# A change to a kernel

A Trainium2 kernel in Tile for eight cores. Each change is traced through the code before it is run; then its result is given, and at the end why.

## The inputs

From the reference program:

~~~python
D_MODEL = 1024
BATCH = 1
SEQ = 512
DEPTH = 1
ATTN_HEADS = 8
HEAD_DIM = 64
ATTN_WIDTH = ATTN_HEADS * HEAD_DIM
IDX_HEADS = 8
IDX_DIM = 64
TOPK_MAX = 256
Q_BLOCK = 128
POOL_WINDOWS = (2, 4, 8, 16)
POOL_GROUPS = len(POOL_WINDOWS)
POOL_WIDTH = D_MODEL - ATTN_WIDTH
POOL_GROUP_DIM = POOL_WIDTH // POOL_GROUPS
REL_BUCKETS = 32
REL_MAX_DIST = 128
N_GROUPS = 4
EXPERTS_PER_GROUP = 8
N_EXPERTS = N_GROUPS * EXPERTS_PER_GROUP
TOP_K_INNER = 2
D_EXPERT = 256
LN_EPS = 1e-5
DEEPNORM_ALPHA = (2 * DEPTH) ** 0.25
DEEPNORM_BETA = (8 * DEPTH) ** -0.25
Q_OFF = 0
K_OFF = Q_OFF + ATTN_WIDTH
V_OFF = K_OFF + ATTN_WIDTH
IQ_OFF = V_OFF + ATTN_WIDTH
IK_OFF = IQ_OFF + IDX_HEADS * IDX_DIM
IW_OFF = IK_OFF + IDX_DIM
P_OFF = IW_OFF + IDX_HEADS
IN_WIDTH = P_OFF + POOL_WIDTH
kernel_name = 'hybrid_dsa_pool_hmoe_deepnorm'
_drawn_inputs = setup_float32
def setup_float32(seed: int = 0) -> dict:
    key = jax.random.key(0)
    ks = jax.random.split(key, 17)
    nrm = lambda k, shape, s: jax.random.normal(k, shape, jnp.float32) * s
    col_scale = jnp.ones((IN_WIDTH,), jnp.float32).at[V_OFF:IQ_OFF].set(DEEPNORM_BETA)
    return {
        'x': nrm(ks[0], (BATCH, SEQ, D_MODEL), 1.0),
        'w_in': nrm(ks[1], (DEPTH, D_MODEL, IN_WIDTH), D_MODEL ** -0.5) * col_scale,
        'w_pool': nrm(ks[2], (DEPTH, POOL_GROUPS, POOL_GROUP_DIM, POOL_GROUP_DIM), POOL_GROUP_DIM ** -0.5),
        'pool_scale': 1.0 + nrm(ks[3], (DEPTH, POOL_WIDTH), 0.05),
        'w_out': nrm(ks[4], (DEPTH, D_MODEL, D_MODEL), D_MODEL ** -0.5) * DEEPNORM_BETA,
        'rel_bias': nrm(ks[5], (REL_BUCKETS, ATTN_HEADS), 0.5),
        'ln1_g': 1.0 + nrm(ks[6], (DEPTH, D_MODEL), 0.05),
        'ln1_b': nrm(ks[7], (DEPTH, D_MODEL), 0.02),
        'w_r1': nrm(ks[8], (DEPTH, D_MODEL, N_GROUPS), D_MODEL ** -0.5),
        'b_r1': nrm(ks[9], (DEPTH, N_GROUPS), 0.01),
        'w_r2': nrm(ks[10], (DEPTH, D_MODEL, N_EXPERTS), D_MODEL ** -0.5),
        'b_r2': nrm(ks[11], (DEPTH, N_EXPERTS), 0.01),
        'w_gate': nrm(ks[12], (DEPTH, N_EXPERTS, D_MODEL, D_EXPERT), D_MODEL ** -0.5),
        'w_up': nrm(ks[13], (DEPTH, N_EXPERTS, D_MODEL, D_EXPERT), D_MODEL ** -0.5),
        'w_down': nrm(ks[14], (DEPTH, N_EXPERTS, D_EXPERT, D_MODEL), D_EXPERT ** -0.5) * DEEPNORM_BETA,
        'ln2_g': 1.0 + nrm(ks[15], (DEPTH, D_MODEL), 0.05),
        'ln2_b': nrm(ks[16], (DEPTH, D_MODEL), 0.02),
    }
def setup_float32(seed=0):
    import zlib
    import numpy as np
    out = dict(_drawn_inputs(seed))
    spreads = {}
    factors = {'pool_scale': 3.225, 'rel_bias': 2.778, 'b_r1': 29.891, 'b_r2': 8.0, 'ln2_b': 2.861}
    for name, (base, spread) in spreads.items():
        noise = np.random.default_rng([zlib.crc32(name.encode()), seed]).standard_normal(out[name].shape)
        drawn = base * np.exp(spread * noise) if base else spread * noise
        out[name] = __import__('jax').numpy.asarray(drawn.astype(out[name].dtype))
    for name, factor in factors.items():
        out[name] = (out[name] * factor).astype(out[name].dtype)
    return out
def setup_inputs():
    return {k: jnp.asarray(v).astype(jnp.bfloat16) for k, v in setup_float32(0).items()}
~~~

## The kernel

This version passes the check below.

~~~python
import math
from statistics import NormalDist
import ml_dtypes
import numpy as np
import concourse.bass as bass
from concourse import mybir
F = mybir.ActivationFunctionType
A = mybir.AluOpType
X = mybir.AxisListType.X
BF = mybir.dt.bfloat16
F32 = mybir.dt.float32
U32 = mybir.dt.uint32
I32 = mybir.dt.int32
ENG = mybir.EngineType
NEG = -1.0e30
LOW = -(2.0 ** 127)
ALPHA = 2.0 ** 0.25
EPS = 1e-5
GROUP = [list(range(8))]
CAP = 64
NIT = 4
def input_shard_spec():
    c = ("core_a", "core_b", "hbm")
    return {
        "x": (None, c, None),
        "w_gate": (None, c, None, None),
        "w_up": (None, c, None, None),
        "w_down": (None, c, None, None),
    }
def _rel_bucket(n):
    n = np.maximum(n, 0)
    nf = np.maximum(n, 1).astype(np.float32)
    large = 16 + (np.log(nf / np.float32(16)) / np.float32(math.log(8.0)) * np.float32(16)).astype(np.int32)
    large = np.minimum(large, 31)
    return np.where(n < 16, n, large)
def _consts():
    bf = ml_dtypes.bfloat16
    ident = np.eye(128, dtype=np.float32)
    jrev = np.zeros((128, 128), np.float32)
    dup = np.zeros((128, 128), np.float32)
    for a in range(2):
        for i in range(64):
            jrev[a * 64 + 63 - i, a * 64 + i] = 1.0
            dup[a * 64 + i, i] = dup[a * 64 + i, 64 + i] = 1.0
    strict = np.triu(np.ones((128, 128), np.float32), 1)
    iota = np.tile(np.arange(64, dtype=np.float32), (128, 1))
    strict -= 4096.0 * ident
    quad = np.tile(np.eye(32, dtype=np.float32), (4, 4)) / 1024.0
    cbf = np.concatenate([jrev, strict, quad], axis=1).astype(bf)
    thr = np.tile(np.arange(1, 9, dtype=np.float32) * CAP, (128, 1))
    cf = np.concatenate([iota - 4096.0, thr], axis=1)
    m = np.arange(1024)
    dist = 511 - m
    oh = np.zeros((33, 1024), np.float32)
    b = _rel_bucket(dist)
    for i in range(1024):
        oh[b[i] if dist[i] >= 0 else 32, i] = 1.0
    band = np.zeros((8, 128, 3, 128), np.float32)
    caus = np.zeros((8, 128, 512), np.float32)
    row = np.zeros((8, 128, 26), np.float32)
    nd = NormalDist()
    for r in range(8):
        w = (2, 4, 8, 16)[r // 2]
        for o in range(128):
            for kind in range(3):
                cnt = min(o + 1, w) if kind == 0 else w
                for s in range(o - cnt + 1, o + 1):
                    if kind < 2 and s >= 0:
                        band[r, s, kind, o] += 1.0 / cnt
                    if kind == 2 and s < 0:
                        band[r, 128 + s, kind, o] += 1.0 / cnt
                if kind < 2:
                    band[r, o, kind, o] -= 1.0
        for i in range(128):
            q = 64 * r + i % 64
            caus[r, i, q + 1:] = NEG
            n = q + 1
            row[r, i, 10:26] = np.arange(16)
            if n <= 128:
                row[r, i, 0:4] = (0.0, 0.0, -1.0e29, n)
            else:
                row[r, i, 0:4] = (1.0, nd.inv_cdf(1.0 - 124.0 / n), 0.0, 128.0)
                z = nd.inv_cdf(1.0 - 124.0 / n)
                row[r, i, 4:4 + NIT] = 0.8 * 0.75 ** np.arange(NIT) / (n * nd.pdf(z))
    return (np.concatenate([ident, dup], axis=1).astype(bf), cbf, cf.astype(np.float32), oh.astype(bf), band.reshape(8, 128, 384).astype(bf),
            caus.astype(bf), row)
def kernel(tc, ins, outs):
    nc = tc.nc
    PE, V, S, G = nc.tensor, nc.vector, nc.scalar, nc.gpsimd
    id_np, cbf_np, cf_np, oh_np, band_np, caus_np, row_np = _consts()
    id_d = nc.inline_tensor(id_np, name="id_const")
    cbf_d = nc.inline_tensor(cbf_np, name="cbf_const")
    cf_d = nc.inline_tensor(cf_np, name="cf_const")
    oh_d = nc.inline_tensor(oh_np, name="oh_const")
    band_d = nc.inline_tensor(band_np, name="band_const")
    caus_d = nc.inline_tensor(caus_np, name="caus_const")
    row_d = nc.inline_tensor(row_np, name="row_const")
    tab_d = nc.dram_tensor("tab_scratch", [8, 1024], BF)
    win = ins["w_in"][0].rearrange("(k p) n -> p k n", p=128)
    wout = ins["w_out"][0].rearrange("(k p) n -> p k n", p=128)
    xs_in = ins["x"][0]
    out = outs[0][0]
    with tc.sbuf_pool(name="s", bufs=1) as sp, tc.psum_pool(name="p", bufs=1) as pp, tc.manual_schedule(
        engines={ENG.PE, ENG.Activation, ENG.DVE, ENG.SP}
    ):
        def sb(name, shape, dt=BF, tag=None):
            return sp.tile(shape, dt, name=name, tag=tag or name)
        def ps(shape, dt=F32, tag="b"):
            return pp.tile(shape, dt, name="bank", tag=tag, bufs={"b": 3, "L": 4, "w": 1}[tag])
        wz = sb("wz", [128, 512])
        V.memset(wz[:], 0.0)
        p_warm = ps([128, 512], tag="w")
        def warm(n, w=256):
            for _ in range(n * 512 // w):
                PE.matmul(p_warm[:, 0:w], lhsT=wz[:, 0:128], rhs=wz[:, 0:w], start=True, stop=True)
        warm(7, 128)
        xin = sb("xin", [64, 1024])
        idd = sb("idd", [128, 256])
        ident = idd[:, 0:128]
        dup = idd[:, 128:256]
        w_ik = sb("w_ik", [128, 8, 72])
        w_iq = sb("w_iq", [128, 8, 512])
        cbf = sb("cbf", [128, 384])
        cf = sb("cf", [128, 72], F32)
        ohc = sb("ohc", [33, 1024])
        rbx = sb("rbx", [33, 8])
        wk = sb("wk", [128, 8, 128])
        wq = sb("wq", [128, 8, 64])
        wvu = sb("wvu", [128, 8, 2, 64])
        caus = sb("caus", [128, 512])
        row = sb("row", [128, 26], F32)
        band = sb("band", [128, 3, 128])
        bias = sb("bias", [128, 4, 512])
        w_o = sb("w_o", [128, 8, 1024])
        xr = sb("xr", [128, 512])
        wpl = sb("wpl", [64, 8, 128])
        pscale = sb("pscale", [128, 4])
        wr = sb("wr", [128, 2, 4, 40])
        wr1 = sb("wr1", [128, 2, 4, 4])
        wr2 = sb("wr2", [128, 2, 4, 32])
        br = sb("br", [1, 40])
        gb = sb("gb", [128, 2, 512])
        gq = sb("gq", [128, 2, 256])
        wgu = sb("wgu", [128, 4, 2, 8, 256])
        wd = sb("wd", [128, 4, 2, 1024])
        loads = []
        def load(o, i, depth=3):
            d = nc.sync.dma_start(out=o, in_=i, allow_slow_non_contiguous=True)
            if len(loads) >= depth:
                tc.add_manual_dep(
                    d.ins, loads[-depth].ins.name,
                    mybir.DependencyInfo(mybir.DependencyClass.Sync, mybir.DependencyReason.DATA),
                    reason="bounded queue depth",
                )
            loads.append(d)
            return d
        V.memset(rbx[:], NEG)
        nc.sync.dma_start(out=xin[:], in_=xs_in[:, :])
        S.dma_start(out=idd[:], in_=id_d[:, :])
        load(w_ik[:], win[:, :, 2048:2120])
        load(w_iq[:, :, 0:256], win[:, :, 1536:1792])
        load(w_iq[:, :, 256:512], win[:, :, 1792:2048])
        S.dma_start(out=ohc[:], in_=oh_d[:, :])
        S.dma_start(out=rbx[0:32, :], in_=ins["rel_bias"][:, :])
        S.preload_act_table(F.Exp)
        pid = nc.sync.partition_id()
        load(caus[:], caus_d[bass.ds(pid, 1), :, :].rearrange("o p f -> (o p) f"))
        load(row[:], row_d[bass.ds(pid, 1), :, :].rearrange("o p f -> (o p) f"))
        pr2 = (pid // 2) * 128
        load(wk[:], win[:, :, bass.ds(pr2 + 512, 128)])
        load(wq[:], win[:, :, bass.ds(pid * 64, 64)])
        load(wvu[:, :, 0, :], win[:, :, bass.ds(pid * 64 + 1024, 64)])
        load(wvu[:, :, 1, :], win[:, :, bass.ds(pid * 64 + 2120, 64)])
        jrev = cbf[:, 0:128]
        strict = cbf[:, 128:256]
        iota = cf[:, 0:64]
        thr = cf[:, 64:72]
        ones = sb("ones", [128, 128])
        onesf = sb("onesf", [1, 128], F32)
        pairm = sb("pairm", [128, 128], F32)
        quadm = sb("quadm", [128, 128], F32)
        G.memset(ones[:], 1.0)
        G.memset(onesf[:], 1.0)
        pidP = PE.partition_id()
        onec = sb("onec", [128, 1], F32)
        V.memset(onec[:], 1.0)
        halfc = sb("halfc", [128, 1], F32)
        V.memset(halfc[:], 0.5)
        nhalf = sb("nhalf", [128, 1], F32)
        V.memset(nhalf[:], -0.5)
        qblk = sb("qblk", [128, 4, 128])
        iqblk = sb("iqblk", [128, 4, 128])
        G.memset(iqblk[:], 0.0)
        G.memset(qblk[:], 0.0)
        epsr = sb("epsr", [1, 2], F32)
        V.memset(epsr[:], 0.0)
        V.memset(epsr[:, 1:2], EPS)
        top2 = sb("top2", [64, 8], F32)
        V.memset(top2[:], 3.0e38)
        V.memset(br[:], NEG)
        V.memset(wr[:], 0.0)
        xd = sb("xd", [128, 8, 2, 64])
        p_x = ps([128, 8, 64], BF)
        for k in range(8):
            PE.transpose(p_x[:, k, :], xin[:, k * 128:(k + 1) * 128], ident[0:64, 0:64])
        V.tensor_copy(xd[:, :, 0, :], p_x[:])
        S.activation(xd[:, :, 1, :], p_x[:], F.Copy)
        ikT = sb("ikT", [128, 64])
        xA = sb("xA", [128, 8, 512])
        ikA = sb("ikA", [128, 512])
        ks = sb("ks", [128, 256])
        kA = sb("kA", [128, 8, 256])
        qs = sb("qs", [64, 512])
        qA = sb("qA", [64, 8, 64])
        vs = sb("vs", [128, 4, 64])
        us = sb("us", [128, 4, 64])
        vA = sb("vA", [128, 8, 256])
        pls = sb("pls", [64, 512])
        plA = sb("plA", [64, 8, 64])
        with tc.collective(
            replica_groups=GROUP, shared_outs=[ikA[:], xA[:], kA[:], qA[:], vA[:], plA[:]], sems=6
        ) as cc:
            s_ik, s_x, s_k, s_q, s_v, s_pl = cc.sems
            p_ik = ps([128, 64])
            for a in range(2):
                for k in range(8):
                    PE.matmul(p_ik[a * 64:a * 64 + 64, :], lhsT=w_ik[:, k, 0:64], rhs=xd[:, k, 0, :], start=(k == 0), stop=(k == 7))
            V.tensor_copy(ikT[:], p_ik[:])
            i1 = cc.remote_dma_broadcast_einops(ikA[:].rearrange("p (r f) -> p r f", r=8), ikT[:], remote_sem=s_ik, repeat="R p f -> S p R f")
            i2 = cc.remote_dma_broadcast_einops(
                xA[:].rearrange("p k (r f) -> p k r f", r=8), xd[:, :, 0, :], remote_sem=s_x, repeat="R p k f -> S p k R f")
            def iq_half(h):
                p_iq = ps([128, 2, 64], tag="L")
                for j in (2 * h, 2 * h + 1):
                    for k in range(8):
                        PE.matmul(p_iq[:, j - 2 * h, :], lhsT=w_iq[:, k, j * 128:(j + 1) * 128], rhs=xd[:, k, 0, :], start=(k == 0), stop=(k == 7))
                jj = slice(2 * h, 2 * h + 2)
                S.activation(iqblk[0:64, jj, 0:64], p_iq[0:64], F.Copy)
                V.tensor_copy(iqblk[64:128, jj, 64:128], p_iq[64:128])
            iq_half(0)
            p_iw = ps([128, 8])
            for k in range(8):
                PE.matmul(p_iw[:], lhsT=xd[:, k, :, :].rearrange("p a f -> p (a f)"), rhs=w_ik[:, k, 64:72], start=(k == 0), stop=(k == 7))
            iw = sb("iw", [128, 4], F32)
            for a in range(2):
                pr = slice(a * 64, a * 64 + 64)
                V.tensor_copy(iw[pr, :], p_iw[pr, :].rearrange("p (j a) -> p a j", a=2)[:, a, :])
            wdiag = sb("wdiag", [128, 4, 128])
            V.tensor_tensor(wdiag[:], dup.unsqueeze(1).to_broadcast([128, 4, 128]), iw[:].unsqueeze(2).to_broadcast([128, 4, 128]), op=A.mult)
            warm(2)
            iq_half(1)
            cc.wait_inc(s_ik, i1, acquire=[ikA[:]])
            relu = sb("relu", [128, 4, 512])
            for j in range(4):
                p_d = ps([128, 512], tag="L")
                PE.matmul(p_d[:], lhsT=iqblk[:, j, :], rhs=ikA[:], start=True, stop=True)
                if j % 2:
                    V.tensor_scalar(relu[:, j, :], p_d[:], 0.0, None, op0=A.max)
                else:
                    S.activation(relu[:, j, :], p_d[:], F.Relu)
            tab = sb("tab", [8, 1024])
            for hf in range(2):
                p_t = ps([8, 512])
                PE.matmul(p_t[:], lhsT=rbx[:], rhs=ohc[:, hf * 512:(hf + 1) * 512], start=True, stop=True)
                S.activation(tab[:, hf * 512:(hf + 1) * 512], p_t[:], F.Copy)
            S.dma_start(out=tab_d[:, :], in_=tab[:])
            off = 448 - pid * 64
            def toep(head0, nh, step):
                base = tab_d[head0:head0 + 1, bass.ds(off, 512)]
                return bass.AP(tensor=base.tensor, offset=base.offset, ap=[[1, 64], [step * 1024, nh], [1, 512]])
            wo_k = [4, 5, 6, 7, 0, 1, 2, 3]
            def wo_load(n):
                for _ in range(n):
                    k = wo_k.pop(0)
                    load(w_o[:, k, :], wout[:, k, :])
            wo_load(1)
            for a in range(2):
                load(bias[a * 64:(a + 1) * 64, :, :], toep(a, 4, 2))
            nc.sync.dma_start(out=band[:].rearrange("p a b -> p (a b)"), in_=band_d[bass.ds(pid, 1), :, :].rearrange("o p f -> (o p) f"))
            nc.sync.dma_start(out=wpl[:], in_=ins["w_pool"][0].rearrange("g (a c) d -> c (g a) d", a=2))
            nc.sync.dma_start(out=pscale[:], in_=ins["pool_scale"][0].rearrange("(g d) -> d g", d=128), allow_slow_non_contiguous=True)
            nc.sync.dma_start(out=cbf[:], in_=cbf_d[:, :])
            p_s = ps([128, 512])
            for j in range(4):
                PE.matmul(p_s[:], lhsT=wdiag[:, j, :], rhs=relu[:, j, :], start=(j == 0), stop=False, skip_group_check=True)
            st6 = sb("st6", [128, 6], F32)
            mv = sb("mv", [128, 2], F32)
            sig = sb("sig", [128, 1], F32)
            t = sb("t", [128, 1], F32)
            dn = sb("dn", [128, NIT], F32)
            V.bn_stats(st6[:], p_s[:])
            V.bn_aggr(mv[:], st6[:])
            G.tensor_tensor(sig[:], mv[:, 1:2], halfc[:], op=A.pow)
            G.tensor_scalar(pairm[:], dup, 1.0 / 1024.0, None, op0=A.mult)
            V.scalar_tensor_tensor(t[:], mv[:, 0:1], row[:, 0:1], row[:, 2:3], op0=A.mult, op1=A.add)
            cc.wait_inc(s_x, i2, acquire=[xA[:]])
            tok4 = (pidP % 2) * 256
            PE.matmul(p_s[:], lhsT=ident, rhs=caus[:], start=False, stop=True, skip_group_check=True)
            xb = sb("xb", [128, 512])
            S.activation(xb[:], p_s[:], F.Copy)
            p_k = ps([128, 256], tag="L")
            for k in range(8):
                PE.matmul(p_k[:], lhsT=wk[:, k, :], rhs=xA[:, k, bass.ds(tok4, 256)], start=(k == 0), stop=(k == 7))
            S.activation(ks[:], p_k[:], F.Copy)
            i3 = cc.remote_dma_broadcast_einops(kA[:], ks[:], remote_sem=s_k, repeat="R p f -> S p R f")
            p_q = ps([64, 512], tag="L")
            for k in range(8):
                PE.matmul(p_q[:], lhsT=wq[:, k, :], rhs=xA[:, k, :], start=(k == 0), stop=(k == 7))
            S.activation(qs[:], p_q[:], F.Copy, scale=0.125)
            i3q = cc.remote_dma_broadcast_einops(qA[:], qs[:], remote_sem=s_q, rearrange="R p (S f) -> S p R f")
            p_vu = ps([128, 4, 128])
            for tt in range(4):
                for k in range(8):
                    PE.matmul(p_vu[:, tt, :], lhsT=xA[:, k, tt * 128:(tt + 1) * 128], rhs=wvu[:, k, :, :].rearrange("p a f -> p (a f)"), start=(k == 0), stop=(k == 7))
            vs_done = S.activation(vs[:], p_vu[:, :, 0:64], F.Copy)
            S.activation(us[:], p_vu[:, :, 64:128], F.Copy)
            warm(3)
            i4 = cc.remote_dma_broadcast_einops(vA[:], vs[:].rearrange("p t f -> p (t f)"), remote_sem=s_v, repeat="R p f -> S p R f")
            def gated(d, gate):
                tc.add_manual_dep(
                    d.ins, gate.ins.name,
                    mybir.DependencyInfo(mybir.DependencyClass.Sync, mybir.DependencyReason.DATA),
                    reason="exchange first",
                )
            def gated_wo(n, gate):
                n0 = len(loads)
                wo_load(n)
                gated(loads[n0], gate)
            junk = sb("junk", [128, 512])
            cnt = sb("cnt", [128, NIT + 1], F32)
            tm = sb("tm", [128, 1], F32)
            V.scalar_tensor_tensor(t[:], sig[:], row[:, 1:2], t[:], op0=A.mult, op1=A.add)
            V.tensor_scalar(dn[:], row[:, 4:4 + NIT], sig[:], None, op0=A.mult)
            for n in range(NIT):
                c = cnt[:, n:n + 1]
                V.tensor_scalar(junk[:], xb[:], t[:], 0.0, op0=A.is_ge, op1=A.add, accum_out=c)
                V.scalar_tensor_tensor(tm[:], dn[:, n:n + 1], -121.0, t[:], op0=A.mult, op1=A.add)
                V.scalar_tensor_tensor(t[:], c, dn[:, n:n + 1], tm[:], op0=A.mult, op1=A.add)
            ind = sb("ind", [128, 512], F32)
            m = sb("m", [128, 1], F32)
            c = cnt[:, NIT:NIT + 1]
            y = sb("y", [128, 512], F32)
            pen = sb("pen", [128, 16], F32)
            v8 = sb("v8", [128, 16], F32)
            v8b = sb("v8b", [128, 16], F32)
            mb = sb("mb", [128, 512])
            bad = sb("bad", [128, 2], F32)
            V.tensor_scalar(ind[:], p_s[:], t[:], 0.0, op0=A.is_ge, op1=A.add, accum_out=c)
            V.scalar_tensor_tensor(y[:], ind[:], LOW, p_s[:], op0=A.mult, op1=A.add)
            V.tensor_tensor(m[:], row[:, 3:4], c, op=A.subtract)
            V.max(v8[:, 0:8], y[:])
            V.tensor_scalar(pen[:], row[:, 10:26], m[:], LOW, op0=A.is_ge, op1=A.mult)
            V.tensor_scalar(bad[:, 0:1], m[:], 16.5, None, op0=A.is_gt)
            V.scalar_tensor_tensor(v8b[:, 0:8], v8[:, 0:8], LOW / 2, pen[:, 0:8], op0=A.max, op1=A.add)
            V.scalar_tensor_tensor(bad[:, 1:2], m[:], -0.5, bad[:, 0:1], op0=A.is_lt, op1=A.add)
            p_fl = ps([1, 1])
            PE.matmul(p_fl[:], lhsT=bad[:, 1:2], rhs=onec[:], start=True, stop=True)
            fl = sb("fl", [1, 1], I32)
            S.activation(fl[:], p_fl[:], F.Copy)
            V.match_replace(ind[:], v8b[:, 0:8], y[:], LOW)
            V.max(v8[:, 8:16], ind[:])
            V.scalar_tensor_tensor(v8b[:, 8:16], v8[:, 8:16], LOW / 2, pen[:, 8:16], op0=A.max, op1=A.add)
            V.match_replace(y[:], v8b[:, 8:16], ind[:], LOW)
            fv = nc.values_load(fl[0:1, 0:1], engines=(ENG.DVE,), min_val=0, max_val=128)
            V.tensor_scalar(mb[:], y[:], -1.0e38, NEG, op0=A.is_gt, op1=A.mult)
            p_pl = ps([64, 4, 128])
            for o in range(4):
                PE.matmul(p_pl[:, o, :], lhsT=us[:, o, :], rhs=band[:, 0 if o == 0 else 1, :], start=True, stop=(o == 0))
                if o:
                    PE.matmul(p_pl[:, o, :], lhsT=us[:, o - 1, :], rhs=band[:, 2, :], start=False, stop=True)
            pls_done = S.activation(pls[:], p_pl[:].rearrange("p a b -> p (a b)"), F.Copy)
            i5 = cc.remote_dma_broadcast_einops(plA[:], pls[:], remote_sem=s_pl, rearrange="R p (S f) -> S p R f")
            def small(o, i):
                nc.sync.dma_start(out=o, in_=i, allow_slow_non_contiguous=True)
            def spread(j, n):
                base = ins[n][0:1, :]
                if j < 2:
                    small(gb[:, j, :], bass.AP(tensor=base.tensor, offset=base.offset, ap=[[512, 2], [0, 64], [1, 512]]))
                else:
                    small(gq[:, j - 2, :], bass.AP(tensor=base.tensor, offset=base.offset, ap=[[256, 4], [0, 32], [1, 256]]))
            wo_load(2)
            gated_wo(1, pls_done)
            small(cf[:], cf_d[:, :])
            small(br[:, 0:4], ins["b_r1"][:, :])
            small(br[:, 8:40], ins["b_r2"][:, :])
            wo_load(1)
            small(xr[0:64, :], xs_in[:, 0:512])
            wo_load(1)
            small(xr[64:128, :], xs_in[:, 512:1024])
            wo_load(1)
            spread(0, "ln1_g")
            wo_load(1)
            spread(1, "ln1_b")
            moe_loads = []
            for e in range(4):
                for m, n in ((0, "w_gate"), (1, "w_up")):
                    src = ins[n][0][e].rearrange("(k p) n -> p k n", p=128)
                    for h in range(2):
                        moe_loads.append((wgu[:, e, m, 4 * h:4 * h + 4], src[:, 4 * h:4 * h + 4]))
            for h in range(2):
                for e in range(4):
                    src = ins["w_down"][0][e].rearrange("(k p) n -> p k n", p=128)
                    moe_loads.append((wd[:, e, :, h * 512:(h + 1) * 512], src[:, :, h * 512:(h + 1) * 512]))
            def moe_load(n, gate=None):
                for _ in range(n):
                    d = load(*moe_loads.pop(0), depth=4)
                    if gate is not None:
                        gated(d, gate)
            moe_load(1)
            small(wr1[:], ins["w_r1"][0].rearrange("(h p k) n -> p h k n", h=2, k=4))
            moe_load(1)
            small(wr2[:], ins["w_r2"][0].rearrange("(h p k) n -> p h k n", h=2, k=4))
            moe_load(1)
            spread(2, "ln2_g")
            moe_load(1)
            spread(3, "ln2_b")
            moe_load(4)
            p_l = [ps([128, 512], tag="L") for _ in range(4)]
            for j in range(4):
                PE.matmul(p_l[j][:], lhsT=jrev, rhs=bias[:, j, :], start=True, stop=False, skip_group_check=True)
            cc.wait_inc(s_k, i3, acquire=[kA[:]])
            cc.wait_inc(s_q, i3q, acquire=[qA[:]])
            for a in range(2):
                pr = slice(a * 64, a * 64 + 64)
                S.activation(qblk[pr, :, a * 64:a * 64 + 64], qA[:].rearrange("p (j a) f -> p a j f", a=2)[:, a], F.Copy)
            for j in range(4):
                PE.matmul(p_l[j][:], lhsT=qblk[:, j, :], rhs=kA[:, 2 * j:2 * j + 2, :].rearrange("p t f -> p (t f)"), start=False, stop=True, skip_group_check=True)
            cc.wait_inc(s_v, i4, acquire=[vA[:]])
            cc.wait_inc(s_pl, i5, acquire=[plA[:]])
        catT = sb("catT", [128, 8, 64])
        with tc.If(fv > 0):
            m8 = sb("m8", [128, 8], F32)
            V.tensor_copy(y[:], p_s[:])
            with tc.tile_critical(name="topk"):
                with V.Fori(0, 16):
                    V.max(m8[:], y[:])
                    V.match_replace(y[:], m8[:], y[:], LOW)
            V.tensor_scalar(mb[:], y[:], -1.0e38, NEG, op0=A.is_gt, op1=A.mult)
        lg = sb("lg", [128, 4, 512], F32)
        P = sb("P", [128, 4, 512])
        nmax = sb("nmax", [128, 4], F32)
        den = sb("den", [128, 4], F32)
        rden = sb("rden", [128, 4], F32)
        dg = sb("dg", [128, 4, 128])
        PT = sb("PT", [128, 4, 4, 128])
        def soft1(j):
            V.tensor_tensor_reduce(lg[:, j, :], p_l[j][:], mb[:], -1.0, 3.0e38, A.add, A.min, nmax[:, j:j + 1])
            S.activation(P[:, j, :], lg[:, j, :], F.Exp, scale=-1.0, bias=nmax[:, j:j + 1], accum_out=den[:, j:j + 1])
        def soft2(*js):
            for j in js:
                V.reciprocal(rden[:, j:j + 1], den[:, j:j + 1])
            for j in js:
                V.tensor_scalar(dg[:, j, :], ident, rden[:, j:j + 1], None, op0=A.mult)
        def trans(j):
            p_t = ps([128, 4, 128], tag="L")
            for tt in range(4):
                PE.matmul(p_t[:, tt, :], lhsT=P[:, j, tt * 128:(tt + 1) * 128], rhs=dg[:, j, :], start=True, stop=True)
            return p_t
        def evac(j, p_t, dve):
            if dve:
                V.tensor_copy(PT[:, j], p_t[:])
            else:
                S.activation(PT[:, j], p_t[:], F.Copy)
        def pv(j):
            p_av = ps([128, 64])
            for a in range(2):
                h = 2 * j + a
                for tt in range(4):
                    PE.matmul(p_av[a * 64:a * 64 + 64, :], lhsT=vA[:, h, tt * 64:(tt + 1) * 64], rhs=PT[:, j, tt, a * 64:a * 64 + 64], start=(tt == 0), stop=(tt == 3), skip_group_check=True)
            return p_av
        def cat(j, p_av):
            V.tensor_copy(catT[:, j, :], p_av[:])
        def oproj(j):
            for hf in range(2):
                PE.matmul(p_o[hf * 64:hf * 64 + 64, :], lhsT=catT[:, j, :], rhs=w_o[:, j, hf * 512:(hf + 1) * 512], start=False, stop=(j == 3), skip_group_check=True)
        for j in range(3):
            soft1(j)
        warm(2)
        p_m = ps([128, 4, 64])
        for g in range(4):
            for a in range(2):
                PE.matmul(p_m[:, g, :], lhsT=wpl[:, 2 * g + a, :], rhs=plA[:, 2 * g + a, :], start=(a == 0), stop=(a == 1))
        V.tensor_tensor(catT[:, 4:8, :], p_m[:], pscale[:].unsqueeze(2).to_broadcast([128, 4, 64]), op=A.mult)
        soft2(0)
        soft1(3)
        p_o = ps([128, 512])
        def pool_o(k, first=False):
            for hf in range(2):
                PE.matmul(p_o[hf * 64:hf * 64 + 64, :], lhsT=catT[:, k, :], rhs=w_o[:, k, hf * 512:(hf + 1) * 512], start=first, stop=False, skip_group_check=True)
        pool_o(4, True)
        t0 = trans(0)
        soft2(1)
        pool_o(5)
        t1 = trans(1)
        evac(0, t0, True)
        evac(1, t1, False)
        pool_o(6)
        a0 = pv(0)
        soft2(2, 3)
        t2 = trans(2)
        t3 = trans(3)
        evac(2, t2, False)
        evac(3, t3, True)
        S.preload_act_table(F.Sqrt)
        pool_o(7)
        a1 = pv(1)
        cat(0, a0)
        oproj(0)
        cat(1, a1)
        a2 = pv(2)
        oproj(1)
        cat(2, a2)
        a3 = pv(3)
        oproj(2)
        cat(3, a3)
        oproj(3)
        G.tensor_copy(wr[:, :, :, 0:4], wr1[:])
        G.tensor_copy(wr[:, :, :, 8:40], wr2[:])
        def ln_a(res, parts, w, mat, nm, wn=0):
            yy = sb("yy" + nm, [128, w], F32)
            sq = sb("sq" + nm, [128, w])
            n = len(parts)
            st = sb("st" + nm, [128, 2 * n], F32)
            p_st = ps([128, 2])
            warm(wn)
            PE.matmul(p_st[:], lhsT=onesf[:], rhs=epsr[:], start=True, stop=False)
            for h, p_y in enumerate(parts):
                hs = slice(h * w // n, (h + 1) * w // n)
                V.scalar_tensor_tensor(yy[:, hs], res[:, hs], ALPHA, p_y, op0=A.mult, op1=A.add, accum_out=st[:, 2 * h:2 * h + 1])
                if h == 1:
                    V.scalar_tensor_tensor(sq[:, hs], yy[:, hs], 1.0, yy[:, hs], op0=A.mult, op1=A.mult, accum_out=st[:, 2 * h + 1:2 * h + 2])
                else:
                    S.activation(sq[:, hs], yy[:, hs], F.Square, accum_out=st[:, 2 * h + 1:2 * h + 2])
                PE.matmul(p_st[:], lhsT=mat, rhs=st[:, 2 * h:2 * h + 2], start=False, stop=(h == n - 1))
            return yy, p_st
        def ln_b(yy, p_st, w, g, nm):
            mv = sb("lmv" + nm, [128, 2], F32)
            ssq = sb("ssq" + nm, [128, 1], F32)
            sd = sb("sd" + nm, [128, 1], F32)
            u1 = sb("u1" + nm, [128, w], F32)
            V.tensor_copy(mv[:], p_st[:])
            S.activation(ssq[:], p_st[:, 0:1], F.Square)
            S.activation(sd[:], ssq[:], F.Sqrt, scale=-1.0, bias=mv[:, 1:2])
            V.scalar_tensor_tensor(u1[:], yy[:], mv[:, 0:1], g, op0=A.subtract, op1=A.mult)
            return sd, u1
        def ln_c(sd, u1, b, o):
            V.reciprocal(sd[:], sd[:])
            return V.scalar_tensor_tensor(o, u1[:], sd[:], b, op0=A.mult, op1=A.add)
        hb = sb("hb", [128, 512])
        yy, p_st = ln_a(xr[:], [p_o[:, 0:256], p_o[:, 256:512]], 512, pairm[:], "1", 2)
        warm(7)
        rs, u1 = ln_b(yy, p_st, 512, gb[:, 0, :], "1")
        S.preload_act_table(F.Exp)
        hb_done = ln_c(rs, u1, gb[:, 1, :], hb[:])
        hA = sb("hA", [128, 4, 1024])
        cA = sb("cA", [128, 4, 4])
        recv = sb("recv", [128, 2, 8, 256], tag="xA")
        oA = sb("oA", [128, 2, 8, 256], tag="w_iq")
        yp = sb("yp", [128, 4, 1024], tag="w_o")
        with tc.collective(replica_groups=GROUP, shared_outs=[hA[:], cA[:], recv[:], oA[:]], sems=7) as cc:
            s_h0, s_h1, s_c, s_y0, s_y1, s_o0, s_o1 = cc.sems
            s_y, s_o = (s_y0, s_y1), (s_o0, s_o1)
            j0 = cc.remote_dma_broadcast_einops(hA[:, :, 0:512], hb[0:64, :], remote_sem=s_h0, repeat="R (t i) f -> S (R i) t f", sizes=dict(t=4, i=16))
            j1 = cc.remote_dma_broadcast_einops(hA[:, :, 512:1024], hb[64:128, :], remote_sem=s_h1, repeat="R (t i) f -> S (R i) t f", sizes=dict(t=4, i=16))
            hT = sb("hT", [128, 2, 4, 64])
            p_h = ps([128, 4, 128], BF)
            for k in range(4):
                PE.transpose(p_h[:, k, :], hb[:].rearrange("p (j k) -> p k j", k=4)[:, k, :], ident)
            V.tensor_copy(hT[:].rearrange("p h c t -> p c h t"), p_h[:].rearrange("p c (h t) -> p c h t", h=2))
            p_r = ps([64, 40])
            PE.matmul(p_r[:], lhsT=ones[0:1, 0:64], rhs=br[:], start=True, stop=False)
            for k in range(8):
                PE.matmul(p_r[:], lhsT=hT[:, k // 4, k % 4, :], rhs=wr[:, k // 4, k % 4, :], start=False, stop=(k == 7))
            warm(14)
            gm = sb("gm", [64, 8], F32)
            gi = sb("gi", [64, 8], U32)
            V.max_with_indices(gm[:], gi[:], p_r[:, 0:8])
            gif = sb("gif", [64, 1], F32)
            V.tensor_copy(gif[:], gi[:, 0:1])
            gpen = sb("gpen", [64, 4], F32)
            V.tensor_scalar(gpen[:], row[0:64, 10:14], gif[:], NEG, op0=A.not_equal, op1=A.mult)
            lsel = sb("lsel", [64, 32], F32)
            V.tensor_tensor(lsel[:].rearrange("p (g e) -> p g e", g=4), p_r[:, 8:40].rearrange("p (g e) -> p g e", g=4), gpen[:].unsqueeze(2).to_broadcast([64, 4, 8]), op=A.add)
            em = sb("em", [64, 8], F32)
            V.max(em[:], lsel[:])
            nem = sb("nem", [64, 1], F32)
            V.tensor_scalar(nem[:], em[:, 0:1], -1.0, None, op0=A.mult)
            V.tensor_copy(top2[:, 0:2], em[:, 0:2])
            ngm = sb("ngm", [64, 1], F32)
            V.tensor_scalar(ngm[:], gm[:, 0:1], -1.0, None, op0=A.mult)
            E = sb("E", [64, 32], F32)
            S.activation(E[:], lsel[:], F.Exp, bias=nem[:])
            eg = sb("eg", [64, 4], F32)
            seg = sb("seg", [64, 1], F32)
            S.activation(eg[:], p_r[:, 0:4], F.Exp, bias=ngm[:], accum_out=seg[:])
            S.preload_act_table(F.Silu)
            mrk = sb("mrk", [64, 32], F32)
            V.match_replace(mrk[:], top2[:], lsel[:], LOW)
            cw = sb("cw", [64, 32], F32)
            sw = sb("sw", [64, 1], F32)
            V.scalar_tensor_tensor(cw[:], mrk[:], LOW / 2, E[:], op0=A.is_lt, op1=A.mult, accum_out=sw[:])
            V.tensor_tensor(sw[:], sw[:], seg[:], op=A.mult)
            rw = sb("rw", [64, 1], F32)
            V.reciprocal(rw[:], sw[:])
            cmb = sb("cmb", [64, 32])
            cmb_done = V.tensor_scalar(cmb[:], cw[:], rw[:], None, op0=A.mult)
            moe_load(len(moe_loads), cmb_done)
            j2 = cc.remote_dma_broadcast_einops(cA[:], cmb[:], remote_sem=s_c, rearrange="R (t i) (S e) -> S (R i) t e", sizes=dict(t=4, i=16, e=4))
            cc.wait_inc(s_h0, j0, acquire=[hA[:, :, 0:512]])
            cc.wait_inc(s_h1, j1, acquire=[hA[:, :, 512:1024]])
            cc.wait_inc(s_c, j2, acquire=[cA[:]])
            msk = sb("msk", [128, 4, 4])
            V.tensor_scalar(msk[:], cA[:], 0.0, None, op0=A.is_gt)
            p_c = ps([128, 5, 4])
            for tt in range(4):
                for tp in range(tt + 1):
                    PE.matmul(p_c[:, tt, :], lhsT=strict if tp == tt else ones, rhs=msk[:, tp, :], start=(tp == 0), stop=(tp == tt))
            for tp in range(4):
                PE.matmul(p_c[:, 4, :], lhsT=ones, rhs=msk[:, tp, :], start=(tp == 0), stop=(tp == 3))
            posf = sb("posf", [128, 4, 4], F32)
            mx = sb("mx", [1, 1], F32)
            nj = sb("nj", [1, 8], F32)
            nxf = sb("nxf", [1, 1], F32)
            nxi = sb("nxi", [1, 1], I32)
            D = sb("D", [128, 4, 4, CAP])
            xg = sb("xg", [128, 8, 4 * CAP])
            wsl = sb("wsl", [128, 2], F32)
            DT = sb("DT", [128, 2, 4, 128])
            ys = sb("ys", [128, 2, 1024])
            sg = [sb("sg%d" % e, [128, 2, CAP], F32) for e in range(4)]
            aT = [sb("aT%d" % e, [128, 2, CAP]) for e in range(4)]
            yx = sb("yx", [128, 4, 1024], tag="lg")
            for tt in range(4):
                V.tensor_tensor(D[:, tt], iota.unsqueeze(1).to_broadcast([128, 4, CAP]), p_c[:, tt, :].unsqueeze(2).to_broadcast([128, 4, CAP]), op=A.is_equal)
            V.tensor_reduce(mx[:], p_c[0:1, 4, :], axis=X, op=A.max)
            V.tensor_scalar(nj[:], thr[0:1, :], mx[:], 0.0, op0=A.is_lt, op1=A.add, accum_out=nxf[:])
            V.tensor_scalar(nxf[:], nxf[:], 4.0, None, op0=A.mult)
            V.tensor_copy(nxi[:], nxf[:])
            V.tensor_copy(posf[:], p_c[:, 0:4, :])
            def gather(kks, acts):
                p_gs = [ps([128, 2, 4 * CAP], tag="L") for _ in kks]
                for tt in range(4):
                    for kk, p_g in zip(kks, p_gs):
                        for b in range(2):
                            k = kk * 2 + b
                            PE.matmul(p_g[:, b, :], lhsT=hA[:, tt, k * 128:(k + 1) * 128], rhs=D[:, tt].rearrange("p e c -> p (e c)"), start=(tt == 0 and b == 0), stop=(tt == 3), skip_group_check=True)
                for kk, p_g, act in zip(kks, p_gs, acts):
                    if act:
                        S.activation(xg[:, kk * 2:kk * 2 + 2, :], p_g[:], F.Copy)
                    else:
                        V.tensor_copy(xg[:, kk * 2:kk * 2 + 2, :], p_g[:])
            gather((0, 1), (True, True))
            nx = nc.values_load(nxi[0:1, 0:1], engines=(ENG.PE, ENG.Activation, ENG.DVE, ENG.Pool, ENG.SP), min_val=0, max_val=32)
            D2 = sb("D2", [128, 4, CAP])
            Dw = sb("Dw", [128, 4, CAP])
            xr2 = sb("xr2", [CAP, 1024], tag="plA")
            xg2 = sb("xg2", [128, 8, CAP], tag="kA")
            DT2 = sb("DT2", [CAP, 4, 128], tag="P")
            ys2 = sb("ys2", [CAP, 1024], tag="relu")
            sg2 = sb("sg2", [CAP, 256], F32)
            ar2 = sb("ar2", [CAP, 256])
            aT2 = sb("aT2", [128, 2, CAP])
            with tc.If(nx > 0):
                V.memset(yx[:], 0.0)
                with tc.For_i(0, nx) as i:
                    e = i % 4
                    pe = posf[:, :, bass.ds(e, 1)]
                    V.tensor_scalar(pe, pe, -float(CAP), None, op0=A.add)
                    V.tensor_tensor(D2[:], iota.unsqueeze(1).to_broadcast([128, 4, CAP]), pe.to_broadcast([128, 4, CAP]), op=A.is_equal)
                    V.tensor_tensor(Dw[:], D2[:], cA[:, :, bass.ds(e, 1)].to_broadcast([128, 4, CAP]), op=A.mult)
                    for hf in range(2):
                        p_g = ps([CAP, 512], tag="L")
                        for tt in range(4):
                            PE.matmul(p_g[:], lhsT=D2[:, tt, :], rhs=hA[:, tt, hf * 512:(hf + 1) * 512], start=(tt == 0), stop=(tt == 3))
                        V.tensor_copy(xr2[:, hf * 512:(hf + 1) * 512], p_g[:])
                    p_t = ps([128, 8, CAP], BF)
                    for k in range(8):
                        PE.transpose(p_t[:, k, :], xr2[:, k * 128:(k + 1) * 128], ident[0:CAP, 0:CAP])
                    V.tensor_copy(xg2[:], p_t[:])
                    p_f = ps([CAP, 2, 256], tag="L")
                    for mm in range(2):
                        for k in range(8):
                            PE.matmul(p_f[:, mm, :], lhsT=xg2[:, k, :], rhs=wgu[:, bass.ds(e, 1), mm, k, :].rearrange("p o f -> p (o f)"), start=(k == 0), stop=(k == 7))
                    S.activation(sg2[:], p_f[:, 0, :], F.Silu)
                    V.tensor_tensor(ar2[:], sg2[:], p_f[:, 1, :], op=A.mult)
                    p_t = ps([128, 2, CAP], BF)
                    for f in range(2):
                        PE.transpose(p_t[:, f, :], ar2[:, f * 128:(f + 1) * 128], ident[0:CAP, 0:CAP])
                    V.tensor_copy(aT2[:], p_t[:])
                    p_t = ps([CAP, 4, 128], BF)
                    for tt in range(4):
                        PE.transpose(p_t[:, tt, :], Dw[:, tt, :], ident)
                    V.tensor_copy(DT2[:], p_t[:])
                    for hf in range(2):
                        hs = slice(hf * 512, (hf + 1) * 512)
                        p_y = ps([CAP, 512])
                        for f in range(2):
                            PE.matmul(p_y[:], lhsT=aT2[:, f, :], rhs=wd[:, bass.ds(e, 1), f, hs].rearrange("p o f -> p (o f)"), start=(f == 0), stop=(f == 1))
                        V.tensor_copy(ys2[:, hs], p_y[:])
                        for tt in range(4):
                            p_y = ps([128, 512], tag="L")
                            PE.matmul(p_y[:], lhsT=DT2[:, tt, :], rhs=ys2[:, hs], start=True, stop=True)
                            V.tensor_tensor(yx[:, tt, hs], p_y[:], yx[:, tt, hs], op=A.add)
            def gate_up(e):
                p_f = ps([128, 2, 2, CAP], tag="L")
                for mm in range(2):
                    for f in range(2):
                        for k in range(8):
                            PE.matmul(p_f[:, mm, f, :], lhsT=wgu[:, e, mm, k, f * 128:(f + 1) * 128], rhs=xg[:, k, e * CAP:(e + 1) * CAP], start=(k == 0), stop=(k == 7))
                S.activation(sg[e][:], p_f[:, 0], F.Silu)
                V.tensor_tensor(aT[e][:], sg[e][:], p_f[:, 1], op=A.mult)
            def down():
                for hf in range(2):
                    for pr in range(2):
                        p_y = ps([128, 512])
                        for a in range(2):
                            e = pr * 2 + a
                            for f in range(2):
                                PE.matmul(p_y[a * 64:a * 64 + 64, :], lhsT=aT[e][:, f, :], rhs=wd[:, e, f, hf * 512:(hf + 1) * 512], start=(f == 0), stop=(f == 1), skip_group_check=True)
                        if pr:
                            V.tensor_scalar(ys[:, pr, hf * 512:(hf + 1) * 512], p_y[:], wsl[:, pr:pr + 1], None, op0=A.mult)
                        else:
                            S.activation(ys[:, pr, hf * 512:(hf + 1) * 512], p_y[:], F.Copy, scale=wsl[:, pr:pr + 1])
            def combine(tts):
                for hf in range(2):
                    for tt in tts:
                        p_y = ps([128, 512], tag="L")
                        for pr in range(2):
                            PE.matmul(p_y[:], lhsT=DT[:, pr, tt, :], rhs=ys[:, pr, hf * 512:(hf + 1) * 512], start=(pr == 0), stop=(pr == 1))
                        o = yp[:, tt, hf * 512:(hf + 1) * 512]
                        if tt % 2:
                            V.tensor_copy(o, p_y[:])
                        else:
                            S.activation(o, p_y[:], F.Copy)
            gather((2, 3), (False, True))
            p_w = ps([128, 2, 4])
            for pr in range(2):
                for tt in range(4):
                    PE.matmul(p_w[:, pr, :], lhsT=D[:, tt, 2 * pr:2 * pr + 2, :].rearrange("p e c -> p (e c)"), rhs=cA[:, tt, :], start=(tt == 0), stop=(tt == 3))
            for pr in range(2):
                for a in range(2):
                    S.activation(wsl[a * 64:a * 64 + 64, pr:pr + 1], p_w[a * 64:a * 64 + 64, pr, 2 * pr + a:2 * pr + a + 1], F.Copy)
            for pr in range(2):
                p_t = ps([128, 4, 128], BF)
                for tt in range(4):
                    PE.transpose(p_t[:, tt, :], D[:, tt, 2 * pr:2 * pr + 2, :].rearrange("p e c -> p (e c)"), ident)
                V.tensor_copy(DT[:, pr], p_t[:])
            for e in range(4):
                gate_up(e)
            down()
            incs = [[], []]
            for half in range(2):
                tp = slice(2 * half, 2 * half + 2)
                combine((2 * half, 2 * half + 1))
                with tc.If(nx > 0):
                    V.tensor_tensor(yp[:, tp], yp[:, tp], yx[:, tp], op=A.add)
                for cq in range(4):
                    incs[half].append(cc.remote_dma_broadcast_einops(
                        recv[cq * 32:cq * 32 + 32, half], yp[:, tp, cq * 256:cq * 256 + 256], remote_sem=s_y[half],
                        rearrange="R (S i) t f -> S (t i) R f", sizes=dict(t=2, i=16)))
                cc.wait_inc(s_y[half], sum(incs[half]), acquire=[recv[:, half]])
            ob = sb("ob", [128, 2, 256])
            hbq = sb("hbq", [128, 2, 256])
            S.preload_act_table(F.Sqrt)
            S.activation(quadm[:], cbf[:, 256:384], F.Copy)
            for half in range(2):
                p_q = ps([128, 256])
                for cq in range(4):
                    h0 = (cq // 2) * 64 + half * 32
                    PE.matmul(p_q[cq * 32:cq * 32 + 32, :], lhsT=ident[:, h0:h0 + 32], rhs=hb[:, (cq % 2) * 256:(cq % 2) * 256 + 256], start=True, stop=True, skip_group_check=True, tile_position=(0, cq * 32))
                S.activation(hbq[:, half], p_q[:], F.Copy)
            warm(3)
            lna = []
            lnb = []
            for half in range(2):
                p_z = ps([128, 256])
                for r in range(8):
                    PE.matmul(p_z[:], lhsT=ident, rhs=recv[:, half, r, :], start=(r == 0), stop=(r == 7))
                lna.append(ln_a(hbq[:, half], [p_z[:]], 256, quadm[:], "2%d" % half))
                if half == 0:
                    lnb.append(ln_b(*lna[0], 256, gq[:, 0, :], "20"))
            def send_o(half):
                ln_c(*lnb[half], gq[:, 1, :], ob[:, half])
                jo = cc.remote_dma_broadcast_einops(oA[:, half], ob[:, half], remote_sem=s_o[half], repeat="R p f -> S p R f")
                cc.wait_inc(s_o[half], jo, acquire=[oA[:, half]])
            send_o(0)
            lnb.append(ln_b(*lna[1], 256, gq[:, 0, :], "21"))
            send_o(1)
        ov = out.rearrange("(r h t) (c f) -> h c t r f", r=8, h=2, c=4)
        for half in range(2):
            for cq in range(4):
                (nc.sync if cq % 2 else S).dma_start(out=ov[half, cq], in_=oA[cq * 32:cq * 32 + 32, half])
~~~

## The check

Each version is built for the chip and then run in the instruction-level simulator with its race detector on. The run must end, and the outputs must be finite and agree with the reference within bounds. A version can fail by a data race, a semaphore race, a deadlock, NaN or inf, wrong values, a read of memory that it has not written, or a refusal by the build. The simulator fills memory that was never written with NaN and refuses most reads of bytes that still belong to an earlier tile. Tile gives a tile its slot at its first write; tiles of one tag take their slots in the order in which the code first writes them, while other ready work may be reordered; a deadlock over slots is found when the kernel is built.

## Change 1, to the kernel above

~~~diff
--- before.py
+++ after.py
@@ -4,6 +4,7 @@
 import numpy as np
 import concourse.bass as bass
 from concourse import mybir
+from concourse.libnrt import PhysicalAddress, get_dma_mask_from_physical, logical_to_physical_core_id
 F = mybir.ActivationFunctionType
 A = mybir.AluOpType
 X = mybir.AxisListType.X
@@ -556,6 +557,7 @@
         cA = sb("cA", [128, 4, 4])
         recv = sb("recv", [128, 2, 8, 256], tag="xA")
         oA = sb("oA", [128, 2, 8, 256], tag="w_iq")
+        G.memset(oA[:], 0.0)
         yp = sb("yp", [128, 4, 1024], tag="w_o")
         with tc.collective(replica_groups=GROUP, shared_outs=[hA[:], cA[:], recv[:], oA[:]], sems=7) as cc:
             s_h0, s_h1, s_c, s_y0, s_y1, s_o0, s_o1 = cc.sems
@@ -779,13 +781,20 @@
                 lna.append(ln_a(hbq[:, half], [p_z[:]], 256, quadm[:], "2%d" % half))
                 if half == 0:
                     lnb.append(ln_b(*lna[0], 256, gq[:, 0, :], "20"))
-            def send_o(half):
-                ln_c(*lnb[half], gq[:, 1, :], ob[:, half])
-                jo = cc.remote_dma_broadcast_einops(oA[:, half], ob[:, half], remote_sem=s_o[half], repeat="R p f -> S p R f")
-                cc.wait_inc(s_o[half], jo, acquire=[oA[:, half]])
-            send_o(0)
+            ln_c(*lnb[0], gq[:, 1, :], ob[:, 0])
             lnb.append(ln_b(*lna[1], 256, gq[:, 0, :], "21"))
-            send_o(1)
+            ln_c(*lnb[1], gq[:, 1, :], ob[:, 1])
+            for arm in tc.SwitchCoreId([ENG.Pool], n=128):
+                me = arm.logical
+                first = me - me % 8
+                phys = [logical_to_physical_core_id(first + r, arm.node_id_4, trn_type="TRN2") for r in range(8)]
+                masks = [get_dma_mask_from_physical(q, phys[0]) for q in phys]
+                to = PhysicalAddress.from_phys(phys[0], node_id=arm.node_id_4)
+                for half in range(2):
+                    cc.remote_dma(oA[:, half, me % 8], ob[:, half], remote_sem=s_o[half], pid=to.pnc, routing_id=to.rid, dma_engine_mask=masks[me % 8])
+                if me % 8 == 0:
+                    for half in range(2):
+                        cc.wait_inc(s_o[half], sum(bin(q).count("1") for q in masks), acquire=[oA[:, half]])
         ov = out.rearrange("(r h t) (c f) -> h c t r f", r=8, h=2, c=4)
         for half in range(2):
             for cq in range(4):
~~~

### Trace

1. The diff, hunk by hunk.
   - Hunk 1 imports `PhysicalAddress`, `get_dma_mask_from_physical` and `logical_to_physical_core_id`. It touches no memory.
   - Hunk 2 adds `G.memset(oA[:], 0.0)` before the second collective. It touches `oA` [128, 2, 8, 256] bf16, tag `w_iq`, bufs 1.
   - Hunk 3 removes `send_o`, with two broadcasts and two unconditional waits on `s_o0` and `s_o1`. It keeps `ln_c` for both halves and adds a `tc.SwitchCoreId` of 128 arms on Pool. Each arm has two `cc.remote_dma` into `oA[:, half, me % 8]`. Arms with `me % 8 == 0` also have two `cc.wait_inc`. The final stores are untouched.

2. Slot of `oA`. Per partition `oA` holds 2*8*256*2 = 8192 bytes, and `w_iq` holds 8*512*2 = 8192 bytes, so the slot does not grow. The memset is now the first write of `oA`. Does an earlier tile still own the slot? `w_iq` is last read by the matmuls of `iq_half(1)`, early in the first collective. The tile release depends on those readers, so the memset waits on PE and the wait can be met. No later code uses `w_iq`. Closed.

3. Legality of the memset. Pool writes SBUF, 4096 bf16 elements per partition, with no PSUM operand. Its neighbours on Pool are `G.tensor_copy(wr[:, :, :, 0:4], wr1[:])` and `G.tensor_copy(wr[:, :, :, 8:40], wr2[:])` before it, and the collective's work after it. None of the operands of the two `G.tensor_copy` lines overlaps `oA`. The Trainium skill's SBUF page describes a shared port pair on which DVE and GpSimd can block each other; that costs time and does not change bytes. Closed.

4. Could a peer's write to core 0's `oA` land before core 0's memset? The memset stands before `with tc.collective(... shared_outs=[hA[:], cA[:], recv[:], oA[:]] ...)`, so it is a tracked access of a shared output before the region is offered to peers. The peer's send is also late: `ob` depends on `recv`, which needs `yp` from every core, core 0 included. That data path alone does not contain core 0's memset; the entry of the collective with `oA` in `shared_outs` is what carries it. The handshake's body is not printed, so this closes on the listed shared output.

5. Order of the normalisation lines. Before: `ln_c` half 0, send, `ln_b` half 1, `ln_c` half 1, send. After: `ln_c(*lnb[0], ..., ob[:, 0])`, then `lnb.append(ln_b(*lna[1], ...))`, then `ln_c(*lnb[1], ..., ob[:, 1])`. `lnb` has one entry before the append, so `lnb[1]` exists when it is read. The two statistics tiles `p_st` and the two `p_z` share tag `b` with three slots. First writes in order: `p_z` half 0, `p_st` half 0, `p_z` half 1, `p_st` half 1. The fourth takes the slot of `p_z` half 0, freed after `ln_a` of half 0 has read it. The order of these PSUM writes is unchanged. Closed.

6. Slices of the transfer. For `me` = 0, 3 and 7 the destination is `oA[:, half, 0]`, `oA[:, half, 3]` and `oA[:, half, 7]`, each [128, 256]; the source `ob[:, half]` is also [128, 256]. The eight senders use disjoint slices. The old `repeat="R p f -> S p R f"` put sender R's block at `oA[:, half, R]`, so the layout read by `ov[half, cq]` is kept. For `me` = 11, `first` = 8 and `me % 8` = 3, so the arms for other chips address their own group of eight. Closed.

7. Destination. `to = PhysicalAddress.from_phys(phys[0], ...)` is the same for all eight cores: the first core of the group. So on each core r the data goes to core 0 only. What is delivered to cores 1 to 7? No other `cc.remote_dma` in the arms names them, and the old broadcast is gone. Nothing is delivered there. This stays open for step 10.

8. Semaphore counts. Core 0 waits for `sum(bin(q).count("1") for q in masks)` on each of `s_o0` and `s_o1`. Sender r passes `masks[r]`, so the eight senders' mask bits sum to the waited count if each engine in the mask posts one increment. The Trainium skill's DMA page says each participating engine's last descriptor is a strongly ordered +1, and that only the full count means that the data has landed. Here the wait is for the full sum over all eight senders, so no partial count passes it. How `cc.remote_dma` credits increments under a mask is not printed, and neither are the mask values. The two halves use separate semaphores, so half 1's increments cannot satisfy half 0's wait.

9. Waits that went with the removed block. Cores 1 to 7 lose both waits on `s_o`. They also receive no increment on `s_o`, since every send targets core 0. No wait there can hang. On core 0 each half has eight incoming sends, its own included, and one wait. Is there a cycle? Core 0's Pool issues both of its sends before either wait, in the same arm, and no peer's send depends on that wait. Closed. The sends read `ob`, whose writers are the two `ln_c` results on DVE, which are tracked accesses of the tile. The final stores on core 0 read `oA` after `acquire=[oA[:, half]]` in its arm.

10. What the final stores read on each core. The unchanged loop issues `dma_start(out=ov[half, cq], in_=oA[cq * 32:cq * 32 + 32, half])` for both halves and all four `cq`, outside the arms, on every core. On core 0, `oA[:, half, 0..7]` holds the eight received blocks, so all 512 x 1024 values are right. On core 3, for half 0 and `cq` = 0, it reads `oA[0:32, 0]`, on each of 32 partitions eight blocks r of 256 columns. The writers of those bytes on core 3 are the memset only: its own send of `ob` goes to core 0's slice 3, not to its local slice. Even core 3's own share is missing. The last trip, half 1 with `cq` = 3, reads `oA[96:128, 1]`, also all zero. The same holds for cores 1, 2 and 4 to 7.

11. Is that a read of unwritten memory? The memset covers all 4096 elements of each of the 128 partitions, and the tile is no longer `w_iq`. The read is of written, finite bytes. NaN and a stale-tile refusal are excluded; the bytes are exact zeros.

12. Does any line limit the outputs to core 0? `input_shard_spec` shards only `x`, `w_gate`, `w_up` and `w_down`; nothing marks `out` as belonging to one core. Every core stores the whole of `out`. In the passing code all eight do so with all rows, and the full broadcast served exactly that. Were the DRAM tensor shared, seven stores of zeros would overlap the right one; were it one per core, seven outputs would be zero. The reference is a layer-normalised result with a gain near 1, far from zero. Only a comparison that looks at core 0 alone would accept this, and no printed line says that it does.

13. Ranking. The slot, slices, order and counts close on what is printed. The unseen parts are the mask semantics and the handshake of the collective. The fault that holds on every schedule is that cores 1 to 7 store zeros as their output, finite and wrong. The forecast is wrong values; the main doubt is whether outputs of cores other than 0 are compared.

Verdict before the run: it gives wrong values (chance of passing: 30 in 100).

### Result

The version passed the check.

## Why change 1 passed

A near version read memory that it had not written, or went out of bounds:

~~~text
concourse.bass_interp.WorkerFailure: Worker process crashed during simulation: 2 (exit code 1), 3 (exit code 1), 4 (exit code 1), 5 (exit code 1), 6 (exit code 1), 7 (exit code 1), 8 (exit code 1)
Worker 2 raised RuntimeError: Attempt to read data for sbuf tensor oA_704 (id: 100) accessed memory that's potentially conflicting with
- w_iq_136 (line 108, id: 10)
(The other workers' errors are in this exception's `raised`, and on stderr.)
~~~

From that version to this one:

~~~diff
--- before.py
+++ after.py
@@ -558,4 +558,5 @@
         recv = sb("recv", [128, 2, 8, 256], tag="xA")
         oA = sb("oA", [128, 2, 8, 256], tag="w_iq")
+        G.memset(oA[:], 0.0)
         yp = sb("yp", [128, 4, 1024], tag="w_o")
         with tc.collective(replica_groups=GROUP, shared_outs=[hA[:], cA[:], recv[:], oA[:]], sems=7) as cc:
~~~

The easiest place to break is the unchanged closing loop, `dma_start(out=ov[half, cq], in_=oA[cq * 32:cq * 32 + 32, half])`, which runs on all eight cores. After the change every `cc.remote_dma` goes to `phys[0]`, so on the seven other cores nothing remote fills `oA`. The near version, without the added line, failed there: workers 2 to 8 crashed, and worker 2's message says that `oA_704` was read where `w_iq_136` may still own the bytes. Worker 1, likely the group's first core, is not listed.

`G.memset(oA[:], 0.0)` writes all 4096 elements per partition, so the shared slot passes from `w_iq` to `oA` on every core. In the kernel before the change the removed broadcast, `repeat="R p f -> S p R f"`, filled every core's `oA`.

On the first core the eight senders fill disjoint slices `oA[:, half, me % 8]`, and `acquire=[oA[:, half]]` makes the stores wait for the summed mask count. On the others, a read after the join waits for the largest count that any arm announced, and the join pads the other arms up to it, so nothing hangs.

The seven others store zeros, yet the version passed. The check therefore likely compares only the first core's output; no printed line says so. The simulator pass settles nothing about the chip.

The trace in hindsight. Step 13 went wrong. Step 12 had seen, rightly, that "Only a comparison that looks at core 0 alone would accept this"; step 13 still counted the zeros on cores 1 to 7 as a failure. That assumed that every core's output is compared, which was not established. The printed code pointed the other way: all the final sends, and the only `cc.wait_inc` on `s_o`, serve `me % 8 == 0`, while the `memset` gives the remaining cores defined bytes to store. That is the shape of a deliberate gather to one core whose result alone matters. It was a strong hint, not proof.

Step 9 is also inexact in saying that cores 1 to 7 "lose both waits": a read of `oA` after the join waits for the largest count over the arms, with the other arms padded up to it. Its argument that Pool issues the sends "before either wait" is off too, since `cc.wait_inc` as called here declares a count for the acquired `oA[:, half]` and itself holds no engine. Its conclusion of no hang stands.

Steps 10 and 11 were right: those cores read zeros, and the memset excludes a stale read. The zeros that step 13 called the fault are still in the passing version.

To carry over. When a broadcast becomes a gather to one core, check who writes the destination on the cores that no longer receive, since their unchanged reads still need an owned tile, and settle which core's output is compared before calling the fill a wrong value.
